# A change to a kernel

A Trainium2 kernel in raw Bass. Each change is traced through the code before it is run; then its result is given, and at the end why.

## The inputs

From the reference program:

~~~python
D_MODEL = 1024
BATCH = 1
SEQ = 256
DEPTH = 2
MEM_LEN = 256
N_EVEN = (DEPTH + 1) // 2
N_ODD = DEPTH // 2
D_FF = 2816
NORM_EPS = 1e-6
ATTN_BLOCK = 128
RET_HEADS = 4
RET_DK = 128
RET_DV = 128
RET_CHUNK = 128
RET_ROPE_BASE = 10000.0
SSM_HEADS = 8
SSM_HEAD_DIM = 64
SSM_D_INNER = SSM_HEADS * SSM_HEAD_DIM
SSM_D_STATE = 64
SSM_GROUPS = 2
SSM_CONV = 4
SSM_CHUNK = 128
SSM_CONV_DIM = SSM_D_INNER + 2 * SSM_GROUPS * SSM_D_STATE
EVEN_SPLITS = (RET_HEADS * RET_DK, RET_HEADS * RET_DK, RET_HEADS * RET_DV, RET_HEADS * RET_DV, SSM_D_INNER, SSM_CONV_DIM, SSM_HEADS)
EVEN_IN = sum(EVEN_SPLITS)
EVEN_MIX = RET_HEADS * RET_DV + SSM_D_INNER
NSA_HEADS = 8
NSA_KV_HEADS = 2
NSA_HEAD_DIM = 64
NSA_CMP_BLOCK = 32
NSA_CMP_STRIDE = 16
NSA_CMP_HIDDEN = 256
NSA_SEL_BLOCK = 64
NSA_TOPN = 16
NSA_WINDOW = 512
NSA_SEL_QBLOCK = 64
NSA_FORCE_SCORE = 1e6
SWA_HEADS = 8
SWA_KV_HEADS = 2
SWA_HEAD_DIM = 64
SWA_WINDOW = 128
ODD_IN = sum(ODD_SPLITS)
XATTN_HEADS = 4
~~~

The reference program's inputs, by name, type and shape:

~~~text
x: float32 [1, 256, 1024]
mem: float32 [1, 256, 1024]
norm_w: float32 [2, 4, 1024]
final_norm_w: float32 [1024]
mem_norm_w: float32 [1024]
ffn_w_gate: float32 [2, 2, 1024, 2816]
ffn_w_up: float32 [2, 2, 1024, 2816]
ffn_w_down: float32 [2, 2, 2816, 1024]
xattn_wq: float32 [2, 1024, 1024]
xattn_wkv: float32 [2, 1024, 2048]
xattn_wo: float32 [2, 1024, 1024]
even_w_in: float32 [1, 1024, 3336]
even_w_out: float32 [1, 1024, 1024]
ssm_conv_w: float32 [1, 4, 768]
ssm_conv_b: float32 [1, 768]
ssm_dt_bias: float32 [1, 8]
ssm_a_log: float32 [1, 8]
ssm_d: float32 [1, 8]
ssm_norm_w: float32 [1, 512]
odd_w_in: float32 [1, 1024, 2072]
odd_w_out: float32 [1, 1024, 1024]
nsa_cmp_pe: float32 [1, 2, 32, 64]
nsa_cmp_w1: float32 [1, 2, 2048, 256]
nsa_cmp_w2: float32 [1, 2, 256, 64]
swa_sinks: float32 [1, 8]
~~~

## The kernel

This version passes the check below. Parts that the changes do not touch are left out, as marked.

~~~python
from contextlib import ExitStack
import numpy as np
import concourse.bass as bass
from concourse import mybir
F32 = mybir.dt.float32
F32R = mybir.dt.float32r
BF16 = mybir.dt.bfloat16
ALU = mybir.AluOpType
ACT = mybir.ActivationFunctionType
AX = mybir.AxisListType
P = 128
SEQ, MEM, D = 256, 256, 1024
TT = SEQ // P
KT = D // P
DFF = 2816
CW = 256
FJ = DFF // CW
CHUNK = KT * CW
EPS = 1e-6
RING = 3
# ... lines 21 to 29 left out
CMP_PAIRS = CMP_BLK // 2
# ... lines 31 to 45 left out
        at, w = CONSTS[name]
# ... lines 47 to 72 left out
        both = np.zeros((P, width))
# ... lines 74 to 92 left out
    at, n = {}, 0
# ... lines 94 to 98 left out
    for layer in range(2):
# ... lines 100 to 123 left out
def build(nc, d, out):
    at, n_chunks = chunk_plan()
    ctx = ExitStack()
    with ctx:
# ... lines 128 to 133 left out
        ps = ctx.enter_context(nc.psum_tensor("ps", [P, 8, 512], F32))
        x = sb("x", [P, TT, D])
        xn = sb("xn", [P, TT, D])
        hT = sb("hT", [P, KT, 2, SEQ], F32R)
        hT_hi, hT_lo = hT[:, :, 0, :], hT[:, :, 1, :]
# ... lines 139 to 143 left out
        w_hi = sb("w_hi", [P, RING, CHUNK], F32R)
        w_lo = sb("w_lo", [P, RING, CHUNK], F32R)
# ... lines 146 to 199 left out
        hi_done = sem("hi_done")
        lo_done = sem("lo_done")
        chunks_used = sem("chunks_used")
# ... lines 203 to 208 left out
        x_weighted, row_weighted, quarter_done, sums_added, scaled = (
            sem(n) for n in ("x_weighted", "row_weighted", "quarter_done", "sums_added", "scaled"))
        consts_made = sem("consts_made")
        small_w_set = sem("small_w_set")
        row_done = sem("row_done")
# ... lines 214 to 220 left out
        hT_done = sem("hT_done")
        x_added = sem("x_added")
# ... lines 223 to 227 left out
        cols_hi_done, half_done = sem("cols_hi_done"), sem("half_done")
# ... lines 229 to 237 left out
        oT_done = sem("oT_done")
        k_read, v_read = sem("k_read"), sem("v_read")
        act_step, dve_step, pool_step = sem("act_step"), sem("dve_step"), sem("pool_step")
        SETS = {("norm", 0, 1): 0, "mix0": 1, ("norm", 0, 2): 2, ("norm", 0, 3): 3, ("norm", 1, 0): 4,
# ... lines 242 to 247 stand in the diff
            return 1 + 4 * layer + i if layer or i else 0
        def keys(layer, i):
            return first_keys[:, :, :] if layer + i == 0 else xk[:, 2 * i:2 * i + 2, :]
        def sum_at(v, t):
# ... lines 252 to 254 left out
        def norm_col(v, k):
            c = (8 if v == 1 else nth(v)) * KT + k
# ... lines 257 to 259 left out
        def pieces_of(name):
# ... lines 261 to 281 left out
            src = d["xattn_wo"][layer] if kind == "wo" else d["even_w_out" if layer == 0 else "odd_w_out"][0]
            return [(("k", D), src[2 * P * i:2 * P * (i + 1), :].rearrange("(k p) c -> p k c", p=P))]
        order = sorted((v, k) for k, v in at.items() if k[0] != "ffn")
# ... lines 285 to 347 left out
        es = even_sems
# ... lines 349 to 391 left out
        KV_BANK = [(4, 3, 3, 5, 6, 5, 7, 4), (4, 4, 4, 3, 3, 3, 3, 4)]
        FILL = {("norm", 0, 1): (0, 0), ("norm", 0, 2): (0, 7), ("norm", 0, 3): (1, 0), ("norm", 1, 0): (1, 1), ("norm", 1, 1): (1, 2),
# ... lines 394 to 398 left out
        PV_AFTER = [1, 3, 4, 5]
        PV_BANK = [7, 7, 7, 0]
# ... lines 401 to 424 left out
        def _(sp):
# ... lines 426 to 435 left out
            def ffn(layer, which, first=False):
# ... lines 437 to 439 left out
                down = d["ffn_w_down"][layer, which].rearrange("(j k p) c -> j p k c", k=2, p=P)
                if first:
                    for q in range(4):
                        ks = slice(2 * q, 2 * q + 2)
# ... lines 444 to 446 left out
                    for kh in range(2):
                        ks = slice(4 * kh, 4 * kh + 4)
# ... lines 449 to 464 left out
                if first:
# ... lines 466 to 468 left out
                    sp.wait_ge(start_done, KT)
                    sp.dma_start(turned_raw, d["memT"][:, :, :]).then_inc(memT_in, 16)
                    tables = small_loads()
                    for j in range(2, 6):
                        turn(j)
                        for dst, src in tables[3 * (j - 2):3 * (j - 1)]:
                            sp.dma_start(dst, src).then_inc(small_in, 16)
                    for j, (a, b) in ((6, (0, 4)), (7, (4, 7))):
                        turn(j)
                        with nc.allow_non_contiguous_dma(reason="a few KB of per-channel columns"):
                            for dst, src in strided_loads()[a:b]:
                                sp.dma_start(dst, src).then_inc(small_in, 16)
# ... lines 481 to 491 left out
            for h in range(2):
                hs = slice(h * 512, (h + 1) * 512)
                sp.wait_ge(scaled, h + 1)
                sp.dma_start(out[0, 0:P, hs], xn[:, 0, hs]).then_inc(out_sent, 16)
            sp.wait_ge(xn_done, 1)
            sp.dma_start(out[0, P:2 * P, 512:], xn[:, 1, 512:]).then_inc(out_sent, 16)
            sp.wait_ge(out_sent, 2 * 16 * TT)
        @block.scalar
        def _(act):
# ... lines 501 to 505 left out
            def hi_upto(limit):
                for n in range(made[0], min(limit, n_chunks)):
                    act.wait_ge(raw_in[n % RING], landed(n))
                    if n >= RING:
                        act.wait_ge(chunks_used, n - RING + 1)
                    for hi, _, src in parts_of(n):
# ... lines 512 to 520 stand in the diff
                                             scale=D ** -0.5, accum_out=msum[:, sum_at(v, t) + h:sum_at(v, t) + h + 1])\
                          .then_inc(sq_done, 1)
            def evac_hi(w, dst, tiles=(0, 1)):
                for t in tiles:
                    for kh in range(2):
                        act.wait_ge(transposed, 4 * w + 2 * t + kh + 1)
# ... lines 527 to 538 stand in the diff
                    nc.scalar.activation(dst[:, k, :], turned_raw[:, k, :], ACT.Copy,
                                         scale=norm_col(v, k)).then_inc(done, 1)
            def hi_half(n, kh):
                cs = slice(kh * CHUNK // 2, (kh + 1) * CHUNK // 2)
                nc.scalar.activation(w_hi[:, n % RING, cs], raw[:, n % RING, cs], ACT.Copy)\
                  .then_inc(hi_done if kh else halves_hi, 1)
                made[0] = n + kh
            def start():
                act.wait_ge(norm_cols_in, 16)
                for q in range(4):
# ... lines 549 to 555 left out
                    nc.scalar.activation(w_hi[:, 0, cs], raw[:, 0, cs], ACT.Copy)\
                      .then_inc(quarters_hi if q < 3 else hi_done, 1)
                act.wait_ge(up_half_in, 16)
                hi_half(1, 0)
                act.wait_ge(raw_in[1], landed(1))
                hi_half(1, 1)
            def row_copy(v, bank):
# ... lines 563 to 574 stand in the diff
                if ("norm", layer, i) in FILL:
                    kv_chunk(*FILL["norm", layer, i])
            def kv_chunk(layer, i):
                if i >= 4:
                    act.wait_ge(chunks_used, at["kv", layer, i] + 1)
                    act.wait_ge(rstd_done, 4)
                    for t in range(TT):
                        ins = nc.scalar.activation(xv[:, t, (i - 4) * CW:(i - 3) * CW],
                                                   ps[:, KV_BANK[layer][i], t * CW:(t + 1) * CW], ACT.Copy,
# ... lines 584 to 586 left out
            def ffn(layer, which):
                f, base = 2 * layer + which, at["ffn", layer, which]
                def gate_out(j, used):
                    act.wait_ge(chunks_used, used)
                    if not isinstance(j, int) or j + f:
                        act.wait_ge(gate_read, j + f * FJ)
                    nc.scalar.activation(gate_lo, ps[:, 0:2, SEQ:], ACT.Copy).then_inc(gate_copied, 1)
# ... lines 594 to 598 left out
                def up_out(j, used):
                    act.wait_ge(chunks_used, used)
                    if not isinstance(j, int) or j + f:
                        act.wait_ge(up_read, j + f * FJ)
                    nc.scalar.activation(up_lo, ps[:, 2:4, SEQ:], ACT.Copy).then_inc(up_copied, 1)
                def hidden(count, dst):
                    act.wait_ge(mult_done, count)
                    nc.scalar.activation(dst, gu.rearrange("p (k c) -> p k c", k=2),
                                         ACT.Copy).then_inc(gu_hi_done, 1)
                def turn(j, between=lambda c: None):
                    def split(m):
                        act.wait_ge(raw_in[m % RING], (j - 1) * 16 + landed(m))
                        act.wait_ge(chunks_used, (j - 1) * 3 + (m - RING + 1))
                        nc.scalar.activation(w_hi[:, m % RING, :], raw[:, m % RING, :], ACT.Copy).then_inc(hi_done, 1)
# ... lines 613 to 619 left out
                    act.wait_ge(chunks_used, j * 3 + (base + 2))
# ... lines 621 to 862 left out
            def unit_exp(u, t):
# ... lines 864 to 867 left out
                for h in range(4):
                    if t == 0:
                        dst, src = od.p0[i][:, h, :], ps[:, 0, h * P:(h + 1) * P]
                    else:
                        dst, src = od.p1[i][:, h, :], ps[:, 1 + h % 2, (h // 2) * SEQ:(h // 2 + 1) * SEQ]
# ... lines 873 to 908 left out
            for i, (t, c0, n) in enumerate(spans):
                act.wait_ge(x_added, 4 * 7 + i + 1)
                sums = msum[:, sum_at(9, 0) + i:sum_at(9, 0) + i + 1] if i < 4 else msq[:, 8:9]
                nc.scalar.activation(squares_out.rearrange("p t h c -> p t (h c)")[:, t, c0:c0 + n], x[:, t, c0:c0 + n],
                                     ACT.Square, scale=D ** -0.5, accum_out=sums).then_inc(sq_done, 1)
            for i, (t, h) in enumerate(BLOCKS[:3]):
# ... lines 915 to 917 left out
                nc.scalar.activation(xn[:, t, hs], xn[:, t, hs], ACT.Copy, scale=rstd[:, t:t + 1]).then_inc(scaled, 1)
            act.wait_ge(scaled, 3)
            act.dma_start(out[0, P:2 * P, 0:512], xn[:, 1, 0:512]).then_inc(out_sent, 16)
        @block.vector
        def _(dve):
# ... lines 923 to 928 left out
            def lo_upto(limit):
                for n in range(made[0], min(limit, n_chunks)):
                    dve.wait_ge(hi_done, n + 1)
                    for hi, lo, src in parts_of(n):
                        ins = V.tensor_tensor(lo, src, hi.bitcast(F32), ALU.subtract)
                    ins.then_inc(lo_done, 1)
                    made[0] = n + 1
            def norm_rows():
                c0, lower, upper = sum_at(9, 0), slice(0, 512), slice(512, 1024)
                dve.wait_ge(x_added, 4 * 8)
                dve.wait_ge(chunks_used, n_chunks)
                xs = x[:, 1, 768:]
                V.scalar_tensor_tensor(xs, ps[:, 0, 0:256], half_rstd[:, 1:2], xs, ALU.mult, ALU.add).then_inc(x_added, 1)
                dve.wait_ge(norm_w_in, 16)
                V.tensor_tensor(xn[:, 1, lower], x[:, 1, lower], norm_w[:, lower], ALU.mult).then_inc(row_weighted, 1)
                dve.wait_ge(sq_done, 4 * 9 + 4)
                step(V.tensor_scalar(msq[:, 9:10], msum[:, c0 + 2:c0 + 3], msum[:, c0 + 3:c0 + 4], EPS, ALU.add, ALU.add))
                dve.wait_ge(sq_done, 4 * 9 + 5)
                V.tensor_tensor(msq[:, 1:2], msq[:, 8:9], msq[:, 9:10], ALU.add).then_inc(sums_added, 1)
                dve.wait_ge(x_added, 4 * 8 + 1)
# ... lines 949 to 961 stand in the diff
            def turned_lo(v, hi, lo, ks, hi_sem, done):
                for k in ks:
                    dve.wait_ge(hi_sem, k + 1)
                    V.scalar_tensor_tensor(lo[:, k, :], turned_raw[:, k, :], norm_col(v, k), hi[:, k, :].bitcast(F32),
                                           ALU.mult, ALU.subtract).then_inc(done, 1)
            def lo_half(n, kh):
                cs = slice(kh * CHUNK // 2, (kh + 1) * CHUNK // 2)
                if kh:
                    dve.wait_ge(hi_done, n + 1)
# ... lines 971 to 974 left out
                if kh:
                    ins.then_inc(lo_done, 1)
                made[0] = n + kh
            def start():
                for q in range(4):
# ... lines 980 to 983 left out
                    else:
                        dve.wait_ge(hi_done, 1)
                    V.tensor_tensor(w_lo[:, 0, cs], raw[:, 0, cs], w_hi[:, 0, cs].bitcast(F32), ALU.subtract)\
                     .then_inc(quarters_lo if q < 3 else lo_done, 1)
                lo_half(1, 0)
                lo_half(1, 1)
            def k_out(layer, i):
                dve.wait_ge(chunks_used, at["kv", layer, i] + 1)
# ... lines 992 to 995 left out
            def evac_lo(w, hi, lo, tiles=(0, 1)):
                for t in tiles:
                    for kh in range(2):
                        dve.wait_ge(hT_hi_done, 2 * t + kh + 1)
                        ks, ts = slice(4 * kh, 4 * kh + 4), slice(t * P, (t + 1) * P)
                        V.tensor_tensor(lo[:, ks, ts], ps[:, 2 * t + kh, :].rearrange("p (k c) -> p k c", c=P),
                                        hi[:, ks, ts].bitcast(F32), ALU.subtract).then_inc(hT_done, 1)
            def oT_lo(count, k0, bank):
                dve.wait_ge(oT_hi_done, count)
                V.tensor_tensor(hT_lo[:, k0:k0 + 2, :], ps[:, bank, :].rearrange("p (a c) -> p a c", a=2),
                                hT_hi[:, k0:k0 + 2, :].bitcast(F32), ALU.subtract).then_inc(oT_done, 1)
# ... lines 1007 to 1027 stand in the diff
                    dve.wait_ge(gate_copied, j + (f * FJ + 1))
                    V.tensor_tensor(gate, gate_lo, ps[:, 0:2, 0:SEQ], ALU.add).then_inc(gate_read, 1)
                def gate_scale(j):
                    dve.wait_ge(gate_read, j + (f * FJ + 1))
                    V.tensor_tensor(gate, gate, rstd_row.unsqueeze(1).to_broadcast([P, 2, SEQ]),
                                    ALU.mult).then_inc(gate_scaled, 1)
                def up_sum(j):
                    dve.wait_ge(up_copied, j + (f * FJ + 1))
                    V.tensor_tensor(up, up_lo, ps[:, 2:4, 0:SEQ], ALU.add).then_inc(up_read, 1)
# ... lines 1037 to 1046 left out
                def turn(j, between=lambda c: None):
                    def split(m):
                        dve.wait_ge(hi_done, (j - 1) * 3 + (m + 1))
                        V.tensor_tensor(w_lo[:, m % RING, :], raw[:, m % RING, :],
                                        w_hi[:, m % RING, :].bitcast(F32), ALU.subtract).then_inc(lo_done, 1)
# ... lines 1052 to 1280 left out
            def odd():
                def read(name, b):
# ... lines 1283 to 1285 left out
                    if name[0] == "q":
                        dst = od.qn if name[1] == "n" else od.qs
# ... lines 1288 to 1295 left out
                    else:
                        j = "swa".index(name)
                        for g in range(2):
                            for par in range(2):
                                gs, at_ = slice(64 * g, 64 * g + 64), slice(64 * par, 64 * par + 64)
# ... lines 1301 to 1324 left out
                for t in range(TT):
                    for par in range(2):
                        src = ps[:, 4, t * 128:(t + 1) * 128].rearrange("p (m n) -> p m n", m=4)
# ... lines 1328 to 1372 left out
            def maxima(u):
                a, g = UNITS[u]
                for t in range(TT):
# ... lines 1376 to 1379 left out
                    if t == 0:
                        src = ps[:, 0, :].rearrange("p (h c) -> p h c", h=4)
                    else:
                        src = ps[:, 1:3, :].rearrange("p b (m c) -> p b m c", m=2)
# ... lines 1384 to 1446 left out
        def _(pool):
# ... lines 1448 to 1456 left out
            def norm(v):
                dst = rstd_mem if v == 1 else rstd
# ... lines 1459 to 1468 left out
            def last_norm():
# ... lines 1470 to 1474 left out
                c0 = sum_at(9, 0)
# ... lines 1476 to 1480 left out
            def even():
# ... lines 1482 to 1485 left out
                for i in range(4):
                    pool.wait_ge(es["rot_read"], i + 1)
                    a, b, c, e = ev.rot
                    dst = ev.q_rot if i < 2 else ev.k_rot
# ... lines 1490 to 1512 left out
                    G.tensor_scalar(ev.ld[:, t, h, :], const("after"),
                                    ev.dta[:, 8 * t + h:8 * t + h + 1], None, ALU.mult).then_inc(es["ld_done"], 1)
# ... lines 1515 to 1522 left out
            for v in range(3, 9):
# ... lines 1524 to 1526 left out
                if v == norm_no(1, 1):
                    pool.wait_ge(hT_done, 4 * SETS["norm", 1, 1] + 4)
# ... lines 1529 to 1533 left out
        def _(pe):
            mm = nc.tensor.matmul
            def product3(dst, l_hi, l_lo, r_hi, r_lo, start, stop):
                mm(dst, l_hi, r_hi, start=start, stop=False)
                mm(dst, l_hi, r_lo, start=False, stop=False)
                return mm(dst, l_lo, r_hi, start=False, stop=stop)
            def cols(w, n, k, width, lo, hi):
                return w[:, n % RING, k * width + lo:k * width + hi]
            def to_features(n, dst, a_hi, a_lo, tiles=(0, 1), col0=0, ks=range(KT)):
                for m in tiles:
                    lo, hi = col0 + m * P, col0 + (m + 1) * P
                    for k in ks:
                        last = product3(dst[:, m * SEQ:(m + 1) * SEQ],
                                        cols(w_hi, n, k, CW, lo, hi), cols(w_lo, n, k, CW, lo, hi),
                                        a_hi[:, k, :], a_lo[:, k, :], k == 0, k == KT - 1)
                return last
            def wide_hi(n, bank0, tiles=(0, 1), ks=range(KT)):
                for m in tiles:
# ... lines 1552 to 1563 stand in the diff
                        last = mm(ps[:, bank0 + m, SEQ:], cols(w_lo, n, k, CW, m * P, (m + 1) * P), hT[:, k, 0, :],
                                  start=False, stop=k == KT - 1)
                return last
            def to_tokens(n, dst, width, a_hi, a_lo, col0=0, tiles=(0, 1), ks=range(KT)):
                for t in tiles:
                    ts = slice(t * P, (t + 1) * P)
                    for k in ks:
                        last = product3(dst[:, t * width:(t + 1) * width], a_hi[:, k, ts], a_lo[:, k, ts],
# ... lines 1572 to 1622 stand in the diff
                        pe.wait_ge(memT_done, KT)
# ... lines 1624 to 1634 stand in the diff
                              start=True, stop=True)
                return last
            def rstd_rows(v, bank):
                pe.wait_ge(rstd_done, 2 * v + 2)
                rows_of(rstd, bank).then_inc(row_mm, 1)
            def small_features(w0, width):
                for k in range(KT):
                    c0 = 2 * (w0 + k * width)
                    last = mm(ps[:, 3, :], small_parts[:, c0:c0 + P], hT[:, k, :, :].rearrange("p a c -> p (a c)"),
                              start=k == 0, stop=k == KT - 1)
                return last
            def small_tokens(src, width, both):
                for t in range(TT):
                    for i in range(2):
                        c0 = i * SEQ + t * P
                        last = mm(ps[:, 3, t * width:(t + 1) * width], src[0:2 * width, c0:c0 + P],
                                  both[0:2 * width, :], start=i == 0, stop=i == 1)
# ... lines 1652 to 1658 stand in the diff
                v = norm_no(layer, 3 * which)
                w = SETS.get(("norm", layer, 3 * which))
                if f == 0:
                    for q in range(4):
                        ks = range(2 * q, 2 * q + 2)
# ... lines 1664 to 1666 left out
                        else:
                            pe.wait_ge(hi_done, 1)
                        wide_hi(0, 0, ks=ks)
                        if q < 3:
                            pe.wait_ge(quarters_lo, q + 1)
                        else:
                            pe.wait_ge(lo_done, 1)
                        last = wide_lo(0, 0, ks=ks)
                    used(last)
                    pe.wait_ge(halves_hi, 1)
                    wide_hi(1, 2, ks=range(4))
                    pe.wait_ge(hi_done, 2)
# ... lines 1679 to 1696 stand in the diff
                    used(wide_lo(base + 1, 2))
                    rstd_rows(v, 5)
                def turn(j, first):
                    n = base + 2
                    pe.wait_ge(gate_read, j + f * FJ)
                    pe.wait_ge(hi_done, j * 3 + (n + 1 - 3))
                    wide_hi(n, 0)
                    pe.wait_ge(lo_done, j * 3 + (n + 1 - 3))
                    used(wide_lo(n, 0))
                    if first and f == 0:
                        rstd_rows(0, 5)
                    pe.wait_ge(up_read, j + f * FJ)
                    pe.wait_ge(hi_done, j * 3 + (n + 2 - 3))
                    wide_hi(n + 1, 2)
                    pe.wait_ge(lo_done, j * 3 + (n + 2 - 3))
                    used(wide_lo(n + 1, 2))
                    pe.wait_ge(lo_done, j * 3 + (n + 3 - 3))
# ... lines 1714 to 1720 left out
                pe.wait_ge(lo_done, n + 1)
                if f < 3:
                    key = ("norm", layer + which, 1 - which)
                    hidden_down((f + 1) * FJ, n, False, True, turn_ahead(norm_no(key[1], key[2]), key))
                else:
                    hidden_down((f + 1) * FJ, n, False, True)
            def kv_half(layer, i, half, ks=range(KT)):
                n, bank = at["kv", layer, i], ps[:, KV_BANK[layer][i], :]
                pe.wait_ge(lo_done, n + 1)
                before = [m for m in range(i) if KV_BANK[layer][m] == KV_BANK[layer][i]]
                if before:
                    pe.wait_ge(*kv_out(layer, before[-1]))
                if i < 4:
                    return to_features(n, bank, memT_hi, memT_lo, tiles=(half,), ks=ks)
                return to_tokens(n, bank, CW, memT_hi, memT_lo, tiles=(half,), ks=ks)
# ... lines 1736 to 1748 stand in the diff
                def project(i):
                    pe.wait_ge(lo_done, wq + i + 1)
                    if i == 3:
                        pe.wait_ge(xs_["q_read"], u + 1)
                    used(to_features(wq + i, ps[:, i % 3, :], hT_hi, hT_lo))
# ... lines 1754 to 1763 left out
                def turned(h):
# ... lines 1765 to 1768 left out
                    bank = (3, 1, 2, 3)[h]
# ... lines 1770 to 1782 left out
                pe.wait_ge(hT_done, 4 * SETS["norm", layer, 2] + 4)
# ... lines 1784 to 1791 left out
                scores(3)
                for h in range(XH):
                    turned(h)
                    if h:
# ... lines 1796 to 1803 stand in the diff
                    n = E + e
                    pe.wait_ge(lo_done, n + 1)
                    if bank_free:
                        pe.wait_ge(es[bank_free[0]], bank_free[1])
                    if e < 3:
                        used(to_features(n, ps[:, e % 3, :], hT_hi, hT_lo))
                    else:
                        used(to_tokens(n, ps[:, e % 3, :], CW, hT_hi, hT_lo))
                pe.wait_ge(hT_done, 4 * SETS["norm", 0, 1] + 4)
# ... lines 1813 to 1899 left out
                for t, bank in enumerate((7, 1)):
                    pe.wait_ge(es["s_done"], t + 1)
                    for h in range(RET_H):
                        last = mm(ps[:, bank, h * P:(h + 1) * P], ev.s[:, t, h, :], ev.v[:, t, h * P:(h + 1) * P],
# ... lines 1904 to 1908 left out
                for h in range(RET_H):
                    last = mm(ps[:, 4, h * P:(h + 1) * P], ev.qT[:, 1, h, :], ev.kv[:, h, :], start=True, stop=True)
                last.then_inc(es["o_mm"], 1)
                pe.wait_ge(es["y_ready"], 2)
# ... lines 1913 to 1919 stand in the diff
                pe.wait_ge(*kv_out(0, 5))
                out_chunks(at["mixout", 0, 0], last_bank=lambda: pe.wait_ge(*kv_out(0, 6)),
                           between=turn_ahead(3, ("norm", 0, 2)))
            def odd():
                def project(name, bank):
                    n = at["odd", name]
                    pe.wait_ge(lo_done, n + 1)
                    if name[0] == "q":
                        last = to_features(n, bank, hT_hi, hT_lo)
# ... lines 1929 to 1940 left out
                pe.wait_ge(hT_done, 4 * SETS["norm", 1, 1] + 4)
                small_features(GATE_AT, 3 * NH).then_inc(os_["gate_mm"], 1)
                for c, name in enumerate(ODD_ORDER):
# ... lines 1944 to 1951 left out
                    if c == 3:
                        pe.wait_ge(os_["read"], 3)
                        pe.wait_ge(*kv_out(1, 2))
                        for kv in range(2):
                            for g in range(2):
                                for t in range(TT):
                                    for par in range(2):
                                        c0 = (2 * kv + g) * P + t * 64
# ... lines 1960 to 1966 left out
                def compress(i):
# ... lines 1968 to 1970 left out
                    for k in range(8):
                        pair = 8 * half + k
                        c0 = (kv * CMP_PAIRS + pair) * 64
# ... lines 1974 to 2004 left out
                for t in range(TT):
                    for m in range(4):
                        c0 = 128 * t + 32 * m
# ... lines 2008 to 2019 left out
                for u in range(6):
                    i, half = UNIT_FILL[u]
                    if u < 5:
                        scores(u + 1)
                        ks = range(KT)
                    else:
                        kv_half(1, i, half, range(3))
                        ks = range(3, KT)
# ... lines 2028 to 2044 left out
                out_chunks(at["mixout", 1, 0], lambda i: pe.wait_ge(oT_done, OT_BASE["odd"] + i + 1),
                           between=turn_ahead(7, ("norm", 1, 2)))
            def scores(u):
# ... lines 2048 to 2054 left out
                def head(e, t, last=False):
# ... lines 2056 to 2059 left out
                    c0 = (e // 2) * SEQ
# ... lines 2061 to 2081 left out
            def turned(u):
# ... lines 2083 to 2088 left out
                for b in range(3):
                    pe.wait_ge(os_["p_done"], 2 * u + min(b, 1) + 1)
                    for h in range(4):
                        src = od.p0[i][:, h, :] if b == 0 else od.p1[i][:, h, (b - 1) * P:b * P]
                        last = nc.tensor.transpose(ps[:, 4 + b, h * P:(h + 1) * P], src, ident)
                    last.then_inc(os_["p_T"], 1)
            def values(r):
                u, bank = PV_AFTER[r], PV_BANK[r]
# ... lines 2097 to 2164 left out
~~~

## The check

Each version is built for the chip and then run in the instruction-level simulator with its race detector on. The run must end, and the outputs must be finite and agree with the reference within bounds. A version can fail by a data race, a semaphore race, a deadlock, NaN or inf, wrong values, a read of memory that it has not written, or a refusal by the build. The simulator fills memory that was never written with NaN and refuses most reads of bytes that still belong to an earlier tile.

## Change 1, to the kernel above

~~~diff
--- before.py
+++ after.py
@@ -242,6 +242,9 @@
                 ("norm", 1, 1): 5, ("norm", 1, 2): 6, ("norm", 1, 3): 7}
         HALF_DONE = {0: 2, 4: 4, 5: 6, 6: 8, 8: 10}
         BLOCKS = [(0, 0), (0, 1), (1, 0), (1, 1)]
+        TURN_ORDER = {("norm", 1, 3): [(0, 0), (1, 0), (0, 1), (1, 1)]}
+        def turn_order(key):
+            return TURN_ORDER[key] if key in TURN_ORDER else BLOCKS
         def nth(v):
             return v - 1 if v else 0
         def norm_no(layer, i):
@@ -512,9 +515,9 @@
                         ins = nc.scalar.activation(hi, src, ACT.Copy)
                     ins.then_inc(hi_done, 1)
                     made[0] = n + 1
-            def squares(v, src, ready, tiles=(0, 1)):
+            def squares(v, src, ready, tiles=(0, 1), halves=(0, 1)):
                 for t in tiles:
-                    for h in range(2):
+                    for h in halves:
                         ready(t, h)
                         squared = squares_out[:, t, h, :] if v < 2 or v == 9 else xn[:, t, h * 512:(h + 1) * 512]
                         nc.scalar.activation(squared, src[:, t, h * 512:(h + 1) * 512], ACT.Square,
@@ -527,12 +530,12 @@
                         nc.scalar.activation(dst[:, 4 * kh:4 * kh + 4, t * P:(t + 1) * P],
                                              ps[:, 2 * t + kh, :].rearrange("p (k c) -> p k c", c=P),
                                              ACT.Copy).then_inc(hT_hi_done, 1)
-            def weighted_hi(v, w, blocks):
+            def weighted_hi(v, key, blocks):
                 for t, kh in blocks:
-                    act.wait_ge(transposed, 4 * w + 2 * t + kh + 1)
+                    act.wait_ge(transposed, 4 * SETS[key] + turn_order(key).index((t, kh)) + 1)
                     for k in range(4):
                         nc.scalar.activation(hT_hi[:, 4 * kh + k, t * P:(t + 1) * P],
-                                             ps[:, 2 * t + kh, k * P:(k + 1) * P], ACT.Copy,
+                                             ps[:, turn_order(key).index((t, kh)), k * P:(k + 1) * P], ACT.Copy,
                                              scale=norm_col(v, 4 * kh + k)).then_inc(cols_hi_done, 1)
             def turned_hi(v, dst, ks, done):
                 for k in ks:
@@ -563,12 +566,20 @@
                 act.wait_ge(row_mm, nth(v) + 1)
                 nc.scalar.activation(rstd_row, ps[:, bank, 0:SEQ], ACT.Copy).then_inc(row_read, 1)
             def norm(layer, i):
-                v = norm_no(layer, i)
+                v, key = norm_no(layer, i), ("norm", layer, i)
+                order = turn_order(key)
                 def added(t, h):
-                    act.wait_ge(x_added, 4 * (v - 2) + 2 * t + h + 1)
-                for t in range(TT):
-                    weighted_hi(v, SETS["norm", layer, i], BLOCKS[2 * t:2 * t + 2])
-                    squares(v, x, added, tiles=(t,))
+                    act.wait_ge(x_added, 4 * (v - 2) + order.index((t, h)) + 1)
+                if key in TURN_ORDER:
+                    weighted_hi(v, key, order[:1])
+                    squares(v, x, added, tiles=(0,), halves=(0,))
+                    weighted_hi(v, key, order[1:])
+                    squares(v, x, added, tiles=(0,), halves=(1,))
+                    squares(v, x, added, tiles=(1,))
+                else:
+                    for t in range(TT):
+                        weighted_hi(v, key, order[2 * t:2 * t + 2])
+                        squares(v, x, added, tiles=(t,))
                 if v == 2:
                     act.wait_ge(mem_row_mm, 1)
                     nc.scalar.activation(mem_row[:, :], ps[:, 5, 0:MEM], ACT.Copy).then_inc(mem_row_done, 1)
@@ -949,13 +960,16 @@
                 dve.wait_ge(rstd_done, 2 * 9 + 2)
                 V.scalar_tensor_tensor(xn[:, 1, upper], x[:, 1, upper], rstd[:, 1:2], norm_w[:, upper],
                                        ALU.mult, ALU.mult).then_inc(xn_done, 1)
-            def weighted_lo(v, w, blocks):
+            def weighted_lo(v, key, blocks):
                 for t, kh in blocks:
-                    b = 2 * t + kh
-                    dve.wait_ge(cols_hi_done, 16 * (nth(v) - 1) + 4 * b + 4)
+                    at_ = turn_order(key).index((t, kh))
+                    if key not in TURN_ORDER:
+                        dve.wait_ge(cols_hi_done, 16 * (nth(v) - 1) + 4 * at_ + 4)
                     for k in range(4):
+                        if key in TURN_ORDER:
+                            dve.wait_ge(cols_hi_done, 16 * (nth(v) - 1) + 4 * at_ + k + 1)
                         ks, ts = 4 * kh + k, slice(t * P, (t + 1) * P)
-                        ins = V.scalar_tensor_tensor(hT_lo[:, ks, ts], ps[:, b, k * P:(k + 1) * P],
+                        ins = V.scalar_tensor_tensor(hT_lo[:, ks, ts], ps[:, at_, k * P:(k + 1) * P],
                                                      norm_col(v, ks), hT_hi[:, ks, ts].bitcast(F32),
                                                      ALU.mult, ALU.subtract)
                     ins.then_inc(hT_done, 1)
@@ -1007,21 +1021,23 @@
             def add_residual(last_chunk, coef, norm=None):
                 r[0] += 1
                 lo_upto(last_chunk + 2)
-                for t in range(TT):
-                    for h in range(2):
-                        if t == 0 or h == 0:
-                            dve.wait_ge(row_done, 3 * (r[0] - 1) + 2 * t + h + 1)
-                        elif last_chunk == n_chunks - 1:
-                            dve.wait_ge(quarter_done, 1)
-                        else:
-                            dve.wait_ge(chunks_used, last_chunk + 1)
-                        xs = x[:, t, h * 512:(h + 1) * 512]
-                        by = coef if isinstance(coef, float) else coef[:, t:t + 1]
-                        V.scalar_tensor_tensor(xs, ps[:, 4 + 2 * t + h, :], by, xs,
-                                               ALU.mult, ALU.add).then_inc(x_added, 1)
-                        if norm and (t, h) in ((0, 1), (1, 1)):
-                            weighted_lo(norm_no(norm[1], norm[2]), SETS[norm],
-                                        [(0, 0)] if t == 0 else [(0, 1), (1, 0), (1, 1)])
+                order = turn_order(norm)
+                for i, (t, h) in enumerate(order):
+                    if i < 3:
+                        dve.wait_ge(row_done, 3 * (r[0] - 1) + i + 1)
+                    elif last_chunk == n_chunks - 1:
+                        dve.wait_ge(quarter_done, 1)
+                    else:
+                        dve.wait_ge(chunks_used, last_chunk + 1)
+                    xs = x[:, t, h * 512:(h + 1) * 512]
+                    by = coef if isinstance(coef, float) else coef[:, t:t + 1]
+                    V.scalar_tensor_tensor(xs, ps[:, 4 + 2 * t + h, :], by, xs,
+                                           ALU.mult, ALU.add).then_inc(x_added, 1)
+                    if norm in TURN_ORDER:
+                        if i:
+                            weighted_lo(norm_no(norm[1], norm[2]), norm, order[i - 1:i] if i < 3 else order[2:])
+                    elif norm and i in (1, 3):
+                        weighted_lo(norm_no(norm[1], norm[2]), norm, order[:1] if i == 1 else order[1:])
             def ffn(layer, which):
                 f, base = 2 * layer + which, at["ffn", layer, which]
                 def gate_sum(j):
@@ -1552,12 +1568,6 @@
                     for k in ks:
                         mm(ps[:, bank0 + m, :], cols(w_hi, n, k, CW, m * P, (m + 1) * P),
                            hT[:, k, :, :].rearrange("p a c -> p (a c)"), start=k == 0, stop=False)
-            def wide_hi_rows(n, bank0, t):
-                ts = slice(t * P, (t + 1) * P)
-                for m in range(2):
-                    for k in range(KT):
-                        mm(ps[:, bank0 + m, :].rearrange("p (a c) -> p a c", a=2)[:, :, ts],
-                           cols(w_hi, n, k, CW, m * P, (m + 1) * P), hT[:, k, :, ts], start=t + k == 0, stop=False)
             def wide_lo(n, bank0, ks=range(KT)):
                 for m in range(2):
                     for k in ks:
@@ -1572,51 +1582,64 @@
                                         cols(w_hi, n, k, CW, col0, col0 + width),
                                         cols(w_lo, n, k, CW, col0, col0 + width), k == 0, k == KT - 1)
                 return last
-            def down(n, a_hi, a_lo, first, final, last_bank=None, between=lambda t, h: None):
-                for t in range(TT):
+            def down(n, a_hi, a_lo, first, final, last_bank=None, between=lambda i: None, order=BLOCKS):
+                for i, (t, h) in enumerate(order):
                     ts = slice(t * P, (t + 1) * P)
-                    for h in range(2):
-                        if last_bank and t and h:
-                            last_bank()
-                        if n == n_chunks - 1 and t and h:
-                            for dst, c0 in ((ps[:, 7, 0:256], 512), (ps[:, 0, 0:256], 768)):
-                                for k in range(2):
-                                    last = product3(dst, a_hi[:, k, ts], a_lo[:, k, ts],
-                                                    cols(w_hi, n, k, D, c0, c0 + 256), cols(w_lo, n, k, D, c0, c0 + 256),
-                                                    c0 == 768 and k == 0, k == 1)
-                                if c0 == 512:
-                                    last.then_inc(quarter_done, 1)
-                            continue
-                        for k in range(2):
-                            last = product3(ps[:, 4 + 2 * t + h, :], a_hi[:, k, ts], a_lo[:, k, ts],
-                                            cols(w_hi, n, k, D, h * 512, (h + 1) * 512),
-                                            cols(w_lo, n, k, D, h * 512, (h + 1) * 512),
-                                            first and k == 0, final and k == 1)
-                        if final and 2 * t + h < 3:
-                            last.then_inc(row_done, 1)
-                            between(t, h)
+                    if last_bank and t and h:
+                        last_bank()
+                    if n == n_chunks - 1 and t and h:
+                        for dst, c0 in ((ps[:, 7, 0:256], 512), (ps[:, 0, 0:256], 768)):
+                            for k in range(2):
+                                last = product3(dst, a_hi[:, k, ts], a_lo[:, k, ts],
+                                                cols(w_hi, n, k, D, c0, c0 + 256), cols(w_lo, n, k, D, c0, c0 + 256),
+                                                c0 == 768 and k == 0, k == 1)
+                            if c0 == 512:
+                                last.then_inc(quarter_done, 1)
+                        continue
+                    for k in range(2):
+                        last = product3(ps[:, 4 + 2 * t + h, :], a_hi[:, k, ts], a_lo[:, k, ts],
+                                        cols(w_hi, n, k, D, h * 512, (h + 1) * 512),
+                                        cols(w_lo, n, k, D, h * 512, (h + 1) * 512),
+                                        first and k == 0, final and k == 1)
+                    if final and i < 3:
+                        last.then_inc(row_done, 1)
+                        between(i)
                 return last
             def used(ins):
                 return ins.then_inc(chunks_used, 1)
-            def transposes(w, ready, src=xn, blocks=BLOCKS):
+            def transposes(ready, src=xn, blocks=BLOCKS, order=BLOCKS):
                 for t, kh in blocks:
                     ready(t, kh)
                     for k in range(4):
                         c = (4 * kh + k) * P
-                        last = nc.tensor.transpose(ps[:, 2 * t + kh, k * P:(k + 1) * P],
+                        last = nc.tensor.transpose(ps[:, order.index((t, kh)), k * P:(k + 1) * P],
                                                    src[:, t, c:c + P], ident)
                     last.then_inc(transposed, 1)
-            def x_ready(v):
-                return lambda t, kh: pe.wait_ge(x_added, 4 * (v - 2) + 2 * t + kh + 1)
+            def x_ready(v, key):
+                return lambda t, kh: pe.wait_ge(x_added, 4 * (v - 2) + turn_order(key).index((t, kh)) + 1)
             def turn_ahead(v, key):
-                def between(t, h):
-                    if 2 * t + h:
-                        transposes(SETS[key], x_ready(v), x, [(0, 2 * t + h - 1)])
+                def between(i):
+                    if i:
+                        transposes(x_ready(v, key), x, turn_order(key)[i - 1:i], turn_order(key))
                 return between
+            def first_turned(v, key, n):
+                order, w = turn_order(key), SETS[key]
+                low, high = range(4), range(4, KT)
+                transposes(x_ready(v, key), x, order[2:3], order)
+                pe.wait_ge(hi_done, n + 1)
+                pe.wait_ge(hT_done, 4 * w + 2)
+                wide_hi(n, 0, tiles=(0,), ks=low)
+                transposes(x_ready(v, key), x, order[3:], order)
+                wide_hi(n, 0, tiles=(1,), ks=low)
+                pe.wait_ge(lo_done, n + 1)
+                wide_lo(n, 0, ks=low)
+                pe.wait_ge(hT_done, 4 * w + 4)
+                wide_hi(n, 0, ks=high)
+                used(wide_lo(n, 0, ks=high))
             def norm(v, key):
                 if key in FILL:
                     layer, i = FILL[key]
-                    transposes(SETS[key], x_ready(v), x, [(1, 0)])
+                    transposes(x_ready(v, key), x, [(1, 0)])
                     if v == 2:
                         pe.wait_ge(rstd_done, 4)
                         rows_of(rstd_mem, 5).then_inc(mem_row_mm, 1)
@@ -1624,11 +1647,11 @@
                     kv_half(layer, i, 0, range(4))
                     if v == 7:
                         pe.wait_ge(v_read, 7)
-                    transposes(SETS[key], x_ready(v), x, [(1, 1)])
+                    transposes(x_ready(v, key), x, [(1, 1)])
                     kv_half(layer, i, 0, range(4, KT))
                     used(kv_half(layer, i, 1))
                 else:
-                    transposes(SETS[key], x_ready(v), x, [(1, 0), (1, 1)])
+                    first_turned(v, key, at["ffn", key[1], 1])
             def rows_of(cols_, bank):
                 for t in range(TT):
                     last = mm(ps[:, bank, t * P:(t + 1) * P], cols_[:, t:t + 1].to_broadcast([P, P]), ident,
@@ -1652,7 +1675,7 @@
                 return last
             def ffn(layer, which):
                 f, base = 2 * layer + which, at["ffn", layer, which]
-                def hidden_down(j, n, first, final, between=lambda t, h: None):
+                def hidden_down(j, n, first, final, between=lambda i: None):
                     pe.wait_ge(gu_done, j)
                     used(down(n, gu_hi_last if final else gu_hi, gu_lo_last if final else gu_lo, first, final,
                               between=between))
@@ -1679,18 +1702,13 @@
                     wide_hi(1, 2, ks=range(4, KT))
                     pe.wait_ge(lo_done, 2)
                     used(wide_lo(1, 2))
-                elif f == 3:
-                    pe.wait_ge(hi_done, base + 1)
-                    for t in range(TT):
-                        pe.wait_ge(hT_done, 4 * w + 2 * t + 2)
-                        wide_hi_rows(base, 0, t)
-                else:
+                elif ("norm", layer, 3 * which) in FILL:
                     pe.wait_ge(hT_done, 4 * w + 4)
                     pe.wait_ge(hi_done, base + 1)
                     wide_hi(base, 0)
-                if f:
                     pe.wait_ge(lo_done, base + 1)
                     used(wide_lo(base, 0))
+                if f:
                     pe.wait_ge(hi_done, base + 2)
                     wide_hi(base + 1, 2)
                     pe.wait_ge(lo_done, base + 2)
@@ -1736,13 +1754,14 @@
             def kv_chunk(layer, i):
                 kv_half(layer, i, 0)
                 used(kv_half(layer, i, 1))
-            def out_chunks(first_n, waits=None, last_bank=None, between=lambda t, h: None):
+            def out_chunks(first_n, waits=None, last_bank=None, between=lambda i: None, order=BLOCKS):
                 for i in range(4):
                     if waits:
                         waits(i)
                     pe.wait_ge(lo_done, first_n + i + 1)
                     used(down(first_n + i, hT_hi[:, 2 * i:2 * i + 2, :], hT_lo[:, 2 * i:2 * i + 2, :],
-                              i == 0, i == 3, last_bank if i == 0 else None, between))
+                              i == 0, i == 3, last_bank if i == 0 else None, between,
+                              order if i == 3 else BLOCKS))
             def cross(layer):
                 u = 4 * layer
                 wq, wo = at["wq", layer, 0], at["wo", layer, 0]
@@ -1796,8 +1815,9 @@
                         values(h - 1)
                 values(XH - 1)
                 b = OT_BASE[f"cross{layer}"]
+                key = ("norm", layer, 3)
                 out_chunks(wo, lambda i: pe.wait_ge(oT_done, b + i + 1),
-                           between=turn_ahead(norm_no(layer, 3), ("norm", layer, 3)))
+                           between=turn_ahead(norm_no(layer, 3), key), order=turn_order(key))
             def even():
                 E = at["even", "x0"]
                 def project(e, bank_free=None):
@@ -1913,7 +1933,7 @@
                 for i in range(3, 6):
                     kv_chunk(0, i)
                 pe.wait_ge(*kv_out(0, 2))
-                transposes(SETS["mix0"], lambda t, kh: pe.wait_ge(es["mix_done"], t + 1))
+                transposes(lambda t, kh: pe.wait_ge(es["mix_done"], t + 1))
                 kv_chunk(0, 6)
                 pe.wait_ge(hT_done, 4 * SETS["mix0"] + 4)
                 pe.wait_ge(*kv_out(0, 3))
~~~

### Trace

1. Hunks in order.
- H1: adds `TURN_ORDER` for ("norm",1,3) = [(0,0),(1,0),(0,1),(1,1)] and `turn_order`.
- H2: ACT `squares` gains `halves`.
- H3: ACT `weighted_hi` takes `key`; `transposed` wait and PSUM bank come from the position in the order.
- H4: ACT `norm` interleaves `weighted_hi` and `squares` anew for the key; `x_added` wait by position.
- H5: DVE `weighted_lo`: bank `at_`; for the key, one `cols_hi_done` wait per column block k.
- H6: DVE `add_residual` loops over the order; `row_done`, `x_added`, `weighted_lo` calls regrouped.
- H7: PE `wide_hi_rows` removed.
- H8: PE `down`, `transposes`, `x_ready`, `turn_ahead` by position; new `first_turned` (banks 0 to 3, `hi_done`, `lo_done`, `hT_done`, `chunks_used`).
- H9: PE `norm`: the non-FILL branch calls `first_turned`.
- H10, H11: PE `ffn`: the f == 3 branch goes; FILL norms keep the old path.
- H12 to H14: `out_chunks` passes `order` on chunk 3; `cross` supplies it; `mix0` call loses `SETS`.

2. Keys outside TURN_ORDER. The position in BLOCKS is 2t+kh, so banks and waits are unchanged. `order[:1]` at i = 1 and `order[1:]` at i = 3 equal the old lists. `turn_order(None)` returns BLOCKS. The printed FILL holds (0,1), (0,2), (0,3), (1,0), (1,1); the `v == 7` line inside the FILL branch places (1,2) there too. The rest of FILL is left out. `first_turned` therefore serves (1,3): v = 1+4+3 = 8, w = 7, `at["ffn",1,1]`, f = 3.

3. Counts for the key. `x_added` base 4·6 = 24, positions give 25 to 28. `transposed` base 28 gives 29 to 32. `cols_hi_done` base 16·(7−1) = 96, positions end at 100, 104, 108, 112. `hT_done` base 28 gives 29 to 32. Totals per norm stay 4, 4, 16, 4 and three `row_done`. The later `4 * 7 + i + 1` on `x_added` still starts at 29. `chunks_used` for the base chunk is raised once, now in `first_turned`; `ffn` at f = 3 skips it and goes on to base+1.

4. Deadlock? PE in the last wo chunk: (0,0) bank 4, (1,0) bank 6 then transpose position 0 to bank 0 after `x_added` 25, (0,1) bank 5 then position 1 to bank 1 after 26, (1,1) bank 7 then `used`. DVE: add 0, add 1, lo(pos 0), add 2, lo(pos 1), add 3, lo(pos 2), lo(pos 3). Position 2 needs `x_added` 27, which follows lo(pos 0), which needs ACT on position 0, which needs `transposed` 29: met. `hT_done` 30 needs ACT on position 1; before it ACT's square (0,0) waits `x_added` 25 only. Position 3 needs 28, which follows lo(pos 1) and `chunks_used`. `hi_done` n+1 was already awaited here and needs hi_upto ahead of the norm in lines left out; DVE's `lo_upto(last_chunk + 2)` covers chunk last+1 before the first add, so both `hi_done` and `lo_done` reach base+1 if base = last+1. No cycle forms in the printed waits.

5. Accumulation in `first_turned`. Positions 0 and 1 are (0,0), (1,0): k 0 to 3 for both token tiles, so `hT_done` 30 covers `low`. It also shows banks 0 and 1 read by DVE, and by ACT through `cols_hi_done` 104. `wide_hi` tile 0, low: start at k = 0 on bank 0. The transpose of position 3 goes to bank 3. `wide_hi` tile 1 starts bank 1. `wide_lo` low and both `high` calls carry start False; `stop` at k = 7. The Trainium skill, "PSUM — Partial Sum Buffer", says a first matmul clears bits only in its own bank, so the transposes to banks 2 and 3 leave the groups alone. `wide_hi(base+1, 2)` overwrites banks 2, 3 after `hT_done` 32: ordered. The removed `wide_hi_rows` waits (`hi_done` base+1, `hT_done` 30 and 32) all reappear.

6. hT overwrite against `down` reads? ACT writes `hT_hi[:, 0:4, tile 0]` after `transposed` 29; the last chunk reads k 6, 7, so no overlap, and earlier chunks precede that transpose on PE. Position 2 writes k 4 to 7 of tile 0 after `transposed` 31, whose `x_added` 27 follows `row_done` of (0,1), the last reader of tile 0. Position 3 follows `x_added` 28, after `chunks_used`. Both ordered.

7. Squares. The order is (0,0), (0,1), (1,0), (1,1) as before, so `sq_done` counts keep their meaning for the pool. Waits: (0,1) needs 24+2+1 = 27, (1,0) needs 26, (1,1) needs 28. Each matches the add of that block.

8. The per-column wait in `weighted_lo`. Old form: DVE waits `4 * b + 4`, so all four ACT reads of the bank are complete before DVE reads it. New form: `dve.wait_ge(cols_hi_done, 96 + 4 * at_ + k + 1)`. Run position 0: ACT issues four activations reading `ps[:, 0, k*128:(k+1)*128]`, raising 97, 98, 99, 100, with no wait between them. DVE at k = 0 waits 97 and reads `ps[:, 0, 0:128]` on all 128 partitions. ACT's k = 1, 2, 3 reads of bank 0, all partitions, are at that time unordered against it. Does any line order them? ACT waits on nothing from DVE inside `weighted_hi`, and DVE's adds before it wait only on `row_done`. At k = 3 the wait is 100 and the read is safe. Positions 1, 2, 3 repeat this on banks 1, 2, 3 for k = 0 to 2. The SBUF operand `hT_hi[:, ks, ts]` is correctly covered by the wait for its own k.
The same page of the Trainium skill states that ScalarE and VectorE on one bank and quadrant at once raise a collision, read against read included and at disjoint columns, and that PSUM must be guarded by bank, not by address. In the printed passing code `evac_lo`, `oT_lo`, `gate_sum` and `up_sum` each wait for ACT's whole read of the bank; this is the one place that drops that guard. The overlap is the designed behaviour of the pipelining, so the pair is unordered on every schedule: a PSUM bank conflict.

9. Build. `wide_hi` accepts `tiles` and `ks`, `wide_lo` accepts `ks`; `transposes` callers pass the new arguments; no memory is added. No refusal is visible.

10. Weighing. Counts, flags, data order and waits hold in steps 2 to 7. Step 8 finds DVE reading bank 0 after `cols_hi_done` 97 while ACT still has three reads of that bank outstanding. That conflict comes first, at norm (1,3), before any value is affected. The doubt left is whether the detector counts two reads at disjoint columns as a conflict; the skill's rule does. The forecast is a PSUM bank conflict.

Verdict before the run: it fails with a data race (chance of passing: 25 in 100).

### Result

The version failed with a data race.

~~~text
PsumBankConflict: PSUM bank conflict (core 0): DVE READ(ps) and the earlier Activation READ(ps) both use PSUM bank 0, partitions 0-31, and nothing orders them: the earlier instruction is Activation instruction #642 and engine DVE is only synchronized with Activation instructions through #639.
Prior Instruction I-1590 : ACT Activation out=[dt.float32r@hT_set+1536:[[4096, 128], [1, 128]]] in=[dt.float32@ps_set+384:[[4096, 128], [1, 128]], 0, dt.float32@norm_cols_set+59:[[72, 128], [1, 1]], 0] func=ActivationFunctionType.Copy  update:S[cols_hi_done]++1
Current Instruction I-2870 : DVE TensorScalarPtr wait:S[cols_hi_done]>=97 out=[dt.float32r@hT_set+256:[[4096, 128], [1, 128]]] in=[dt.float32@ps_set:[[4096, 128], [1, 128]], dt.float32@norm_cols_set+56:[[72, 128], [1, 1]], dt.float32@hT_set:[[4096, 128], [1, 128]]] op0=AluOpType.mult reverse0=False op1=AluOpType.subtract reverse1=False apply_transpose=False is_tensor_scalar_addr=False is_scalar_tensor_tensor=True is_tensor_tensor_scan=False negate_second_output=False 
~~~

## Trying a fix

Step 8 found it: `cols_hi_done` >= 97 synchronizes DVE I-2870 only through Activation #639, while #642 (I-1590), the fourth column's activation, still reads bank 0 at `ps_set+384`. The repair is to restore the whole-block wait in `weighted_lo`, keeping the new order.

~~~diff
--- before.py
+++ after.py
@@ -964,9 +964,6 @@
                 for t, kh in blocks:
                     at_ = turn_order(key).index((t, kh))
-                    if key not in TURN_ORDER:
-                        dve.wait_ge(cols_hi_done, 16 * (nth(v) - 1) + 4 * at_ + 4)
+                    dve.wait_ge(cols_hi_done, 16 * (nth(v) - 1) + 4 * at_ + 4)
                     for k in range(4):
-                        if key in TURN_ORDER:
-                            dve.wait_ge(cols_hi_done, 16 * (nth(v) - 1) + 4 * at_ + k + 1)
                         ks, ts = 4 * kh + k, slice(t * P, (t + 1) * P)
                         ins = V.scalar_tensor_tensor(hT_lo[:, ks, ts], ps[:, at_, k * P:(k + 1) * P],
~~~

DVE now waits for 100, 104, 108 and 112, so every ACT read of banks 0 to 3 finishes before the matching DVE read. ACT raises all four counts of a block without waiting on DVE in between, so no deadlock is added. No semaphore total or memory changes. The remaining risk is a fault in `first_turned` or in left-out lines that the first conflict hid; the printed orders make that unlikely. Chance of passing: 88 in 100.

The patched version passed the check.

The patched version passed, so the new order, `first_turned` and the restored bank-wide wait run together without a reported conflict; it was not run on a chip. The patch cures the fault: at all four positions DVE reads a bank after ACT's four reads of it. It gives up the change's per-column overlap of ACT and DVE within a block.

## Why change 1 failed

The rule is in the Trainium skill, "PSUM — Partial Sum Buffer": ScalarE and VectorE must not touch one bank and quadrant at once, two reads at disjoint columns included. Before the change `4 * b + 4` protected these lines, a wait for all four reads. By that page a chip raises `PSUM_COLLISION` when the reads overlap: the run ends with status 1004 and the colliding readers mostly get wrong data (not run on a chip).

The trace in hindsight. Step 8 decided it, and the result settles the doubt of step 10: the detector counts two reads at disjoint columns of one bank as a conflict. Step 2 inferred from the `v == 7` line that `FILL` holds (1,2), and took (1,3) to be outside it although the rest of `FILL` is left out. Step 4 rested on left-out `hi_upto` calls and on the assumption base = last+1; the patched version ran to its end, so no deadlock showed there. Step 8's same conflict on banks 1, 2, 3 was not reported, since the check stopped at bank 0; the patched version replaces that wait for all four positions. What step 8 says of `oT_lo` rests on the ACT lines that raise `oT_hi_done`, which are left out.

To carry over. When a wait between two engines' accesses to PSUM is made finer than one bank, check that at each wait value the other engine has no access to that bank and quadrant that is unordered with the waiting one; disjoint columns and read-only access do not make the overlap safe.
